# A change to a kernel

A Trainium2 kernel in raw Bass. Each change is traced through the code before it is run; then its result is given, and at the end why.

## The inputs

From the reference program:

~~~python
D_MODEL = 1024
BATCH = 1
SEQ = 256
DEPTH = 2
HEAD_DIM = 64
ROT_DIM = HEAD_DIM // 4
ROPE_THETA = 500000.0
EPS = 1e-6
NEG = -1e30
FORCE_SCORE = 1e9
Q_BLOCK = 128
DSA_HEADS = 8
DSA_WIDTH = DSA_HEADS * HEAD_DIM
DSA_KV_RANK = 128
IDX_HEADS = 4
IDX_DIM = 64
DSA_TOPK_MAX = 256
POOL_GROUPS = 4
POOL_WINDOWS = (2, 4, 8, 16)
POOL_WIDTH = 512
POOL_GDIM = POOL_WIDTH // POOL_GROUPS
NSA_HEADS = 8
NSA_KV_HEADS = 2
NSA_REP = NSA_HEADS // NSA_KV_HEADS
NSA_WIDTH = NSA_HEADS * HEAD_DIM
NSA_KV_COLS = 2 * NSA_KV_HEADS * HEAD_DIM
CMP_LEN = 32
CMP_STRIDE = 16
CMP_HIDDEN = 128
SEL_BLOCK = 64
SEL_N = 8
WINDOW = 256
D_FF = 2816
IN_SPLITS = (
    DSA_WIDTH,
    DSA_KV_RANK,
    IDX_HEADS * IDX_DIM,
    IDX_DIM,
    IDX_HEADS,
    POOL_WIDTH,
    NSA_WIDTH,
    NSA_KV_COLS,
    NSA_KV_COLS,
    NSA_KV_COLS,
    NSA_HEADS * 3,
    3 * D_MODEL,
)
N_IN = sum(IN_SPLITS)
kernel_name = "hybrid_dsa_pool_nsa_macaron"
_drawn_inputs = setup_inputs
def setup_inputs(seed: int = 0) -> dict:
    key = jax.random.key(seed)
    ks = jax.random.split(key, 32)
    def nrm(k, shape, scale):
        return jax.random.normal(k, shape, jnp.float32) * scale
    def gain(k, shape):
        return 1.0 + 0.05 * jax.random.normal(k, shape, jnp.float32)
    L, D, F = DEPTH, D_MODEL, D_FF
    start = jax.random.randint(ks[1], (BATCH, 1), 0, 1024)
    positions = (start + jnp.arange(SEQ, dtype=jnp.int32)[None, :]).astype(jnp.int32)
    return {
        "x": nrm(ks[0], (BATCH, SEQ, D), 1.0),
        "positions": positions,
        "ffn1_norm": gain(ks[2], (L, D)),
        "ffn1_gate": nrm(ks[3], (L, D, F), D ** -0.5),
        "ffn1_up": nrm(ks[4], (L, D, F), D ** -0.5),
        "ffn1_down": nrm(ks[5], (L, F, D), F ** -0.5),
        "mix_norm": gain(ks[6], (L, D)),
        "w_in": nrm(ks[7], (L, D, N_IN), D ** -0.5),
        "dsa_kv_norm": gain(ks[8], (L, DSA_KV_RANK)),
        "dsa_w_ukv": nrm(ks[9], (L, DSA_KV_RANK, 2 * HEAD_DIM), DSA_KV_RANK ** -0.5),
        "pool_w": nrm(ks[10], (L, POOL_GROUPS, POOL_GDIM, POOL_GDIM), POOL_GDIM ** -0.5),
        "pool_scale": gain(ks[11], (L, POOL_WIDTH)),
        "nsa_cmp_pos": nrm(ks[12], (L, 2, CMP_LEN, HEAD_DIM), 0.02),
        "nsa_cmp_w1": nrm(ks[13], (L, 2, CMP_LEN * HEAD_DIM, CMP_HIDDEN), (CMP_LEN * HEAD_DIM) ** -0.5),
        "nsa_cmp_w2": nrm(ks[14], (L, 2, CMP_HIDDEN, HEAD_DIM), CMP_HIDDEN ** -0.5),
        "proj_a": nrm(ks[15], (L, DSA_WIDTH, D), DSA_WIDTH ** -0.5),
        "proj_b": nrm(ks[16], (L, POOL_WIDTH, D), POOL_WIDTH ** -0.5),
        "proj_c": nrm(ks[17], (L, NSA_WIDTH, D), NSA_WIDTH ** -0.5),
        "w_out": nrm(ks[18], (L, D, D), D ** -0.5),
        "ffn2_norm": gain(ks[19], (L, D)),
        "ffn2_gate": nrm(ks[20], (L, D, F), D ** -0.5),
        "ffn2_up": nrm(ks[21], (L, D, F), D ** -0.5),
        "ffn2_down": nrm(ks[22], (L, F, D), F ** -0.5),
        "final_norm": gain(ks[23], (D,)),
    }
def setup_inputs(seed=0):
    import zlib
    import numpy as np
    out = dict(_drawn_inputs(seed))
    spreads = {}
    factors = {'dsa_kv_norm': 4.217, 'nsa_cmp_pos': 8.0}
    for name, (base, spread) in spreads.items():
        noise = np.random.default_rng([zlib.crc32(name.encode()), seed]).standard_normal(out[name].shape)
        drawn = base * np.exp(spread * noise) if base else spread * noise
        out[name] = __import__('jax').numpy.asarray(drawn.astype(out[name].dtype))
    for name, factor in factors.items():
        out[name] = (out[name] * factor).astype(out[name].dtype)
    return out
~~~

## The kernel

This version passes the check below. Parts that the changes do not touch are left out, as marked.

~~~python
import math
from contextlib import ExitStack
import numpy as np
import concourse.bass as bass
from concourse import mybir
F32 = mybir.dt.float32
F32R = mybir.dt.float32r
I32 = mybir.dt.int32
ALU = mybir.AluOpType
ACT = mybir.ActivationFunctionType
AX = mybir.AxisListType
P = 128
L, S, D, F = 2, 256, 1024, 2816
TOKS = S // P
KT = D // P
HD, HALF_ROT = 64, 8
# ... lines 17 to 20 left out
TOPK = min(256, S // 4)
N_CMP = (S - 32) // 16 + 1
# ... lines 23 to 29 left out
FI = F // FCH
# ... lines 31 to 35 left out
C_CKV, C_IK, C_IW, C_GATE = 0, 128, 192, 196
C_S = 220
C_IQ, C_KVC, C_KVS, C_KVW, C_QN, C_QD, C_U = 220, 476, 732, 988, 1244, 1756, 2268
# ... lines 39 to 45 left out
K_ID, K_FREQ = 0, 128
KC_FIRST = K_FREQ + HALF_ROT
K_CB, K_CMPB, K_VALID, K_BAND = (KC_FIRST + o for o in (0, 256, 288, 290))
# ... lines 49 to 61 stand in the diff
    kind, qt, _ = BATCHES[b]
    return N_CMP if kind == "cmp" else P * (qt + 1)
def heads_of(b):
    return 8 if BATCHES[b][0] == "cmp" else 4
# ... lines 66 to 74 stand in the diff
    names = ["ckv", "kv", "ik", "iq", "kd", "kvc", "ksw", "qn0", "qn1", "hid", "qd0", "qd1", "gelt", "cmpo"]
    names += turn_names(0)
# ... lines 77 to 83 stand in the diff
PER_BANK = [len(TURNS[0::2]), len(TURNS[1::2])]
def trunk(nc, x_in, pos_in, stream, small_in, w1_in, const_in, final_in, out):
    ctx = ExitStack()
    with ctx:
        def sb(name, shape, dt=F32):
            return ctx.enter_context(nc.sbuf_tensor(name, shape, dt))
        def sem(name):
            return ctx.enter_context(nc.semaphore(name))
        raw = [sb(f"raw{i}", [P, UNIT]) for i in range(RING)]
        whi = [sb(f"whi{i}", [P, UNIT], F32R) for i in range(RING)]
        wlo = [sb(f"wlo{i}", [P, UNIT], F32R) for i in range(RING)]
        x = sb("x", [P, TOKS, D])
        xhi = sb("xhi", [P, KT, S], F32R)
        xlo = sb("xlo", [P, KT, S], F32R)
        z = sb("z", [P, TOKS, ZC])
        gates = sb("gates", [P, TOKS, 3 * D])
        gain = z[:, 0, 0:D]
# ... lines 101 to 106 stand in the diff
        shared_q = sb("shared_q", [P, 2048])
        qnT = shared_q[:, 0:1024].rearrange("p (a t) -> p a t", a=4)
        qdT = shared_q[:, 1024:2048].rearrange("p (a t) -> p a t", a=4)
# ... lines 110 to 113 left out
        ikd = sb("ikd", [P, TOKS, 2, HD])
        kd = sb("kd", [P, TOKS, 2, HD])
        iqT = sb("iqT", [P, 2, S])
        oacc = iqT[:, :, :].rearrange("p a t -> p (a t)")
        ikT = sb("ikT", [P, S])
        kdT = sb("kdT", [P, S])
        kswT = sb("kswT", [P, 2, S])
        zkv = sb("zkv", [P, TOKS, P])
        ckvT = sb("ckvT", [P, S])
# ... lines 123 to 131 stand in the diff
        cos16, sin16 = trig[:, 0], trig[:, 1]
        rot = sb("rot", [P, 2, TOKS, 8, 16])
        stat = sb("stat", [P, 64])
        ss, ms, msh, rs, t0, t1, rs_half, rs_sq = (stat[:, 2 * i : 2 * i + 2] for i in range(8))
        sskv, kms, kmsh, rkv, kt0, kt1 = (stat[:, 16 + 2 * i : 18 + 2 * i] for i in range(6))
# ... lines 137 to 141 left out
        sig = sb("sig", [P, TOKS, 24])
        fac = sb("fac", [P, 8])
        windows = sm[:, 0 : 2 * 16 * 2 * N_CMP].rearrange("p (y k g n) -> p y k g n", y=2, k=16, g=2)
        ROWS = 2 * N_CMP
        hid_v, hid_t = oacc[0:ROWS, 0:256], oacc[0:ROWS, 256:512]
        gelT = oacc[:, 0 : 2 * ROWS].rearrange("p (y n) -> p y n", y=2)
        kcT = sb("kcT", [P, 16])
        vc = ikd[:, 0, :, :]
        posi = sb("posi", [P, TOKS], I32)
# ... lines 151 to 156 left out
        O = [bank("O0"), bank("O1")]
        ACC = [[SC[0], SC[1]], [O[0], O[1]]]
# ... lines 159 to 185 left out
        t_filled = sem("t_filled")
        t_drained = [sem("t_drained0"), sem("t_drained1")]
        t_hi_done = sem("t_hi_done")
# ... lines 189 to 198 stand in the diff
        shifted = sem("shifted")
        windows_done = sem("windows_done")
# ... lines 201 to 207 stand in the diff
        dve_step = sem("dve_step")
        pool_step = sem("pool_step")
        block = ctx.enter_context(nc.Block())
# ... lines 211 to 216 left out
            def then(self, ins, between=None):
                ins.then_inc(self.s, 1)
                self.n += 1
                if between:
                    between()
                self.eng.wait_ge(self.s, self.n)
        def filled(l, name):
            return l * len(TURNS) + TURN_AT[name] + 1
        def wait_drained(eng, l, *names, opening=None):
            last = [0, 0]
            for i in map(TURN_AT.get, names):
                last[i % 2] = max(last[i % 2], i // 2 + 1)
            if opening is not None:
                i = TURN_AT[opening]
                last[i % 2] = max(last[i % 2], i // 2)
            for b in range(2):
                if last[b]:
                    eng.wait_ge(t_drained[b], l * PER_BANK[b] + last[b])
# ... lines 235 to 253 left out
        BY_HALF = [(0, 0), (1, 0), (0, 1), (1, 1)]
# ... lines 255 to 259 left out
        MERGED_ORDER = BY_HALF
        @block.sync
        def _(sp):
# ... lines 263 to 267 left out
            load_unit(0, slice(0, 1))
# ... lines 269 to 284 left out
            for tok in range(TOKS):
                for half in range(2):
                    sl = slice(half * 512, half * 512 + 512)
                    sp.wait_ge(out_ready, 2 * tok + half + 1)
                    sp.dma_start(out_v[:, tok, sl], x[:, tok, sl]).then_inc(out_sent, 16)
            sp.wait_ge(out_sent, 16 * 2 * TOKS)
        @block.gpsimd
        def _(pool):
# ... lines 293 to 348 left out
            with pool.Fori(0, L) as l:
# ... lines 350 to 352 left out
                src = z[:, :, C_IK : C_IK + HD].unsqueeze(2).to_broadcast([P, TOKS, 2, HD])
                pool.tensor_copy(ikd[:, :, :, :], src).then_inc(roped, 1)
# ... lines 355 to 360 left out
                rope(zkv[:, :, 0:HD], 1, False)
                src = zkv[:, :, 0:HD].unsqueeze(2).to_broadcast([P, TOKS, 2, HD])
                pool.tensor_copy(kd[:, :, :, :], src).then_inc(roped, 1)
                pool.wait_ge(gz_drained, l * 24 + 6)
                rope(z[:, :, C_KVS : C_KVS + 128], 2, True)
                pool.wait_ge(roped, l * 8 + 5)
                rope(z[:, :, C_KVW : C_KVW + 128], 2, True)
# ... lines 368 to 372 left out
                for gg in range(4):
                    y_, g = gg // 2, gg % 2
                    for ko in range(2):
                        k = slice(8 * ko, 8 * ko + 8)
                        tokens = kvcT[:, gg, 16 * ko : 16 * ko + 16 * N_CMP].rearrange(
                            "p (n k two) -> p k n two", k=8, two=2)[:, :, :, 0]
                        posn = small[:, W_POS + 16 * y_ + 8 * ko : W_POS + 16 * y_ + 8 * ko + 8]
                        ins = pool.tensor_tensor(
                            windows[:, y_, k, g, :], tokens, posn.unsqueeze(2).to_broadcast([P, 8, N_CMP]), ALU.add)
# ... lines 382 to 387 left out
        def _(act):
            def round_unit(s):
                for c in range(0, UNIT, PART):
                    act.activation(whi[s][:, c : c + PART], raw[s][:, c : c + PART], ACT.Copy).then_inc(hi_done, 1)
# ... lines 392 to 403 left out
            def lift(l, which, tok):
# ... lines 405 to 407 left out
                for half in range(2):
                    act.wait_ge(xt_filled, v * 4 + 2 * tok + half + 1)
                    for k in range(4):
                        g = LIFT_GAIN[which] + half * 4 + k
                        act.activation(
                            xhi[:, half * 4 + k, tok * P : (tok + 1) * P], T[half][:, k * P : (k + 1) * P],
                            ACT.Copy, scale=small[:, g : g + 1],
                        ).then_inc(xhi_done, 1)
            def square(v, tok):
                if tok:
# ... lines 418 to 424 stand in the diff
                at = occ * (FFN_UNITS + MIX_UNITS)
                if occ == 0:
                    lift(l, 0, 0)
# ... lines 428 to 440 left out
                def turn_h(n, j=0):
                    act.wait_ge(ht_filled, n)
                    act.activation(hThi[j].rearrange("p k t -> p (k t)"), T[0][:, :], ACT.Copy).then_inc(ht_hi_done, 1)
# ... lines 444 to 467 left out
                last = FI - 1
                swish(o * FI + last, 0, None)
                turn_h(o * FI + last)
                split(l, at, 3 * last + 2)
                swish(o * FI + last, 1, l * LAYER_UNITS + last * RING + at)
                split(l, at, 3 * last + 3)
# ... lines 474 to 481 left out
            def mixer(l):
                at = FFN_UNITS
                act.wait_ge(rstd_done, lift_of(l, 1) + 1)
                def drain_z(f):
# ... lines 486 to 488 left out
                    act.activation(
                        z[:, tok, lo:hi], G[f % 2][:, 0 : hi - lo], ACT.Copy, scale=rs[:, tok : tok + 1]
# ... lines 491 to 497 left out
                def drain(name, dst, src, **kw):
                    act.wait_ge(t_filled, filled(l, name))
                    mark_drained(act.activation(dst, src, kw.pop("func", ACT.Copy), **kw), name)
                def relu(qt):
                    n = P * (qt + 1)
                    act.wait_ge(s_filled, l * (NB + 2) + qt + 1)
                    if qt:
                        act.wait_ge(index_summed, l * 2 + 1)
                    rl = sm[:, 0 : 4 * n].rearrange("p (a b n) -> p a b n", a=2, b=2)
# ... lines 507 to 510 left out
                        )
                    ins.then_inc(s_drained, 1)
                def exps(b):
# ... lines 514 to 530 stand in the diff
                        drain(
                            name, pT[0:rows, 4 * j : 4 * j + n, :].rearrange("p b q -> p (b q)"),
# ... lines 533 to 539 stand in the diff
                        turn_bank(name)[:, :].rearrange("p (k t) -> p k t", k=4), ACT.Copy,
# ... lines 541 to 546 stand in the diff
                for tok in range(TOKS):
# ... lines 548 to 554 stand in the diff
                split(l, at, 4)
                drain_z(3)
                drain("ckv", ckvT[:, :], turn_bank("ckv")[:, 0:S], scale=small[:, W_KVG : W_KVG + 1])
                split(l, at, 5)
                drain_z(4)
                drain("ik", ikT[:, :], turn_bank("ik")[:, 0:S])
# ... lines 561 to 565 left out
                drain("kd", kdT[:, :], turn_bank("kd")[:, 0:S])
                kvc = turn_bank("kvc")[:, :].rearrange("p (y t) -> p y t", y=2)
                act.wait_ge(t_filled, filled(l, "kvc"))
                act.activation(kvcT[0:HD, 0:4:2, :], kvc[0:HD], ACT.Copy)
                drain("kvc", kvcT[0:HD, 1:4:2, :], kvc[HD:P])
                wait_drained(act, l, "kvc")
                act.dma_start(kvcT[HD:P, :, 0 : S - 1], kvcT[0:HD, :, 1:S]).then_inc(shifted, 16)
# ... lines 573 to 599 left out
                act.wait_ge(t_filled, filled(l, "cmpo"))
                act.activation(kcT[:, 0:N_CMP], turn_bank("cmpo")[:, 0:N_CMP], ACT.Copy, scale=0.5)
                drain(
                    "cmpo", vc[0:N_CMP, :, :].rearrange("p g d -> p (g d)"), turn_bank("cmpo")[0:N_CMP, 64:192],
# ... lines 604 to 607 left out
                split(l, at, 13)
                for k in range(12):
                    c, tok = Z_CHUNKS + k // 2, k % 2
# ... lines 611 to 616 stand in the diff
                    if k < 2:
                        drain(
                            f"band{k}", pooledT[:, 2 * k : 2 * k + 2, :].rearrange("p g t -> p (g t)"),
                            turn_bank(f"band{k}")[:, :],
                        )
                    elif k < 4:
                        name = f"yb{k - 2}"
                        act.wait_ge(t_filled, filled(l, name))
                        for g in range(2):
                            gg = 2 * (k - 2) + g
                            ins = act.activation(
                                ybhi[:, gg, :], turn_bank(name)[:, g * S : (g + 1) * S], ACT.Copy,
                                scale=small[:, W_PSC + gg : W_PSC + gg + 1],
                            )
# ... lines 631 to 644 stand in the diff
                split_mg(1)
                split_mg(2)
                split(l, at, 31)
# ... lines 648 to 669 left out
        def _(dve):
# ... lines 671 to 681 left out
            def subtract_hi(s, part):
                c = slice(part * PART, (part + 1) * PART)
                dve.tensor_tensor(
                    wlo[s][:, c], raw[s][:, c], whi[s][:, c].bitcast(F32), ALU.subtract
                ).then_inc(lo_done, 1)
            def rsqrt(sumsq, m, mh, r, a, b, n, between=None):
                def then(ins):
                    steps.then(ins, between)
                then(dve.tensor_scalar(m, sumsq, 1.0 / n, EPS, ALU.mult, ALU.add))
                dve.tensor_scalar(r.bitcast(I32), m.bitcast(I32), -0.5, float(0x5F3759DF), ALU.mult, ALU.add)
                then(dve.tensor_scalar(mh, m, -0.5, None, ALU.mult))
                for _ in range(3):
                    then(dve.tensor_tensor(a, r, r, ALU.mult))
                    then(dve.tensor_tensor(b, a, mh, ALU.mult))
                    then(dve.scalar_tensor_tensor(r, b, 1.5, r, ALU.add, ALU.mult))
            def lift_tile(l, which, tok, kt):
                if kt % 4 == 0:
                    dve.wait_ge(xhi_done, lift_of(l, which) * 16 + tok * 8 + kt + 4)
                sl = slice(tok * P, (tok + 1) * P)
                g = LIFT_GAIN[which] + kt
                dve.scalar_tensor_tensor(
                    xlo[:, kt, sl], T[kt // 4][:, kt % 4 * P : (kt % 4 + 1) * P], small[:, g : g + 1],
                    xhi[:, kt, sl].bitcast(F32), ALU.mult, ALU.subtract,
# ... lines 705 to 724 left out
            def ffn(l, occ):
# ... lines 726 to 744 left out
                def x_update(tok):
# ... lines 746 to 749 left out
                    for half in range(2):
                        sl = slice(half * 512, half * 512 + 512)
# ... lines 752 to 770 left out
                last = FI - 1
                steps.restart()
                dve.wait_ge(ht_filled, o * FI + last)
# ... lines 774 to 789 left out
            def mixer(l):
                at = FFN_UNITS
                then = steps.then
                def index_scores(qt):
                    n = P * (qt + 1)
                    dve.wait_ge(s_drained, l * (NB + 2) + qt + 1)
                    w = work[:, qt, 0:n]
                    for hh in range(4):
                        r = sm[:, hh * n : (hh + 1) * n]
                        iw = z[:, qt, C_IW + hh : C_IW + hh + 1]
                        if hh == 0:
                            then(dve.tensor_scalar(w, r, iw, None, ALU.mult))
                        else:
                            ins = dve.scalar_tensor_tensor(w, r, iw, w, ALU.mult, ALU.add)
                            if hh == 3:
# ... lines 805 to 808 left out
                    then(dve.tensor_tensor(w, w, const[:, K_CB + S - n : K_CB + S], ALU.add))
# ... lines 810 to 817 left out
                def selection_bias():
# ... lines 819 to 822 left out
                    for qt in range(2):
                        n = P * (qt + 1)
                        w = work[:, qt, 0:n]
                        ins = dve.tensor_tensor(w, w, const[:, K_CB + S - n : K_CB + S], ALU.min)
                    then(ins)
                def mask_and_max(b):
                    kind, qt, _ = BATCHES[b]
                    n, nh = keys_of(b), heads_of(b)
                    w = 16 if kind == "cmp" else n
                    if kind == "cmp":
                        bias = const[:, K_CMPB + 16 * qt : K_CMPB + 16 * qt + n]
                    elif kind == "dsa":
                        bias = work[:, qt, 0:n]
                    else:
                        bias = const[:, K_CB + S - n : K_CB + S]
                    dve.wait_ge(s_filled, l * (NB + 2) + b + 3)
                    if b:
                        dve.wait_ge(exp_done, l * NB + b)
                    dve.memset(unread, 0.0)
                    for hh in range(nh):
                        ins = dve.tensor_tensor_reduce(
                            sm[:, hh * w : hh * w + n], SC[hh % 2][:, (hh // 2) * n : (hh // 2 + 1) * n], bias,
                            1.0, -3.4e38, ALU.add, ALU.max, rowmax[:, hh : hh + 1],
                        )
# ... lines 847 to 855 stand in the diff
                    if kind != "dsa":
                        j = ("cmp", "sel", "win").index(kind)
                        gate = sig[:, qt, 8 * j + 4 * g : 8 * j + 4 * g + nh]
                        if kind == "cmp":
                            then(dve.scalar_tensor_tensor(
# ... lines 861 to 884 stand in the diff
                        dst_lo[:, ks : ks + 4, sl], turn_bank(name)[:, :].rearrange("p (k t) -> p k t", k=4),
                        dst_hi[:, ks : ks + 4, sl].bitcast(F32), ALU.subtract), name)
                def gated(b_, branch, half, tok):
# ... lines 888 to 891 left out
                    own = gates[:, tok, branch * D + half * 512 : branch * D + half * 512 + 512]
                    total = gates[:, tok, D + half * 512 : D + half * 512 + 512]
                    dve.scalar_tensor_tensor(own, own, 1.0, G[tok][:, :], ALU.add, ALU.mult).then_inc(gp_drained, 1)
                    dve.wait_ge(gp_drained, l * 12 + f - 24 + 1)
                    if b_:
                        ins = dve.tensor_tensor(total, total, own, ALU.add)
# ... lines 898 to 902 left out
                then(dve.tensor_scalar(sig[:, :, :], sig[:, :, :], 0.5, 0.5, ALU.mult, ALU.add))
                dve.wait_ge(kv_squares, l * 2 + 2)
                rsqrt(sskv, kms, kmsh, rkv, kt0, kt1, P)
# ... lines 906 to 908 left out
                dve.wait_ge(t_filled, filled(l, "kv"))
                for tok in range(TOKS):
                    ins = dve.tensor_scalar(
                        zkv[:, tok, :], turn_bank("kv")[:, tok * P : (tok + 1) * P], rkv[:, tok : tok + 1], None, ALU.mult
# ... lines 913 to 922 left out
                dve.wait_ge(t_filled, filled(l, "hid"))
# ... lines 924 to 926 left out
                then(dve.tensor_scalar(hid_t, hid_t, 0.044715, 1.0, ALU.mult, ALU.add))
                dve.tensor_tensor(hid_t, hid_t, hid_v, ALU.mult).then_inc(gelu_inner, 1)
                split(l, at, 11)
                dve.wait_ge(gelu_tanh, l + 1)
                dve.scalar_tensor_tensor(hid_t, hid_t, 1.0, hid_v, ALU.add, ALU.mult).then_inc(gelu_done, 1)
# ... lines 932 to 943 stand in the diff
                        mask_and_max(k + LEAD)
                    if k < 8:
                        topk_round()
                    if 2 <= k < 4:
                        name = f"yb{k - 2}"
                        dve.wait_ge(t_hi_done, l * 10 + k - 1)
                        for g in range(2):
                            gg = 2 * (k - 2) + g
                            ins = dve.scalar_tensor_tensor(
                                yblo[:, gg, :], turn_bank(name)[:, g * S : (g + 1) * S],
                                small[:, W_PSC + gg : W_PSC + gg + 1], ybhi[:, gg, :].bitcast(F32),
                                ALU.mult, ALU.subtract)
# ... lines 956 to 976 stand in the diff
                def split_mg(j):
                    split_y(f"mg{j}", 7 + j, xhi, xlo, 4 * MERGED_ORDER[j][1])
                gated(2, 0, 0, 0)
# ... lines 980 to 988 left out
                def x_update(half, tok):
                    sl = slice(half * 512, half * 512 + 512)
                    wait_g(dve, l, 36 + 2 * half + tok)
                    dve.scalar_tensor_tensor(
                        x[:, tok, sl], G[tok][:, :], 0.5, x[:, tok, sl], ALU.mult, ALU.add
# ... lines 994 to 1015 left out
            rsqrt(ss, ms, msh, rs, t0, t1, D)
            dve.wait_ge(final_in_sem, 16)
            for tok in range(TOKS):
                for half in range(2):
                    sl = slice(half * 512, half * 512 + 512)
                    dve.scalar_tensor_tensor(
                        x[:, tok, sl], x[:, tok, sl], rs[:, tok : tok + 1], gain[:, sl], ALU.mult, ALU.mult
                    ).then_inc(out_ready, 1)
        @block.tensor
        def _(pe):
            def mm3(o, ahi, alo, bhi, blo, first, last):
                pe.matmul(o, ahi, bhi, start=first, stop=False)
                pe.matmul(o, ahi, blo, start=False, stop=False)
                return pe.matmul(o, alo, bhi, start=False, stop=last)
# ... lines 1030 to 1042 left out
            def gemm_half(o, tok, hi, lo, k0, s, n, first, last, unit=None, before=None):
                for k in range(4):
# ... lines 1045 to 1048 left out
                    sl = slice(tok * P, (tok + 1) * P)
# ... lines 1050 to 1054 left out
            def ffn(l, occ):
# ... lines 1056 to 1087 left out
                def down(n, base, u, first=False, between=None, turn=None):
                    s, j = u % RING, 1 if between else 0
                    pe.wait_ge(ht_lo_done, n)
                    for tok in range(TOKS):
                        sl = slice(tok * P, (tok + 1) * P)
# ... lines 1093 to 1124 left out
                last = FI - 1
# ... lines 1126 to 1129 left out
                down(o * FI + FI, l * LAYER_UNITS, at + 3 * last + 2, between=lift_between)
            def mixer(l):
                at = FFN_UNITS
                def chunk(c, tok):
# ... lines 1134 to 1136 left out
                    if c == 0:
# ... lines 1138 to 1140 left out
                        for kt in range(KT):
                            wait_lifted(l, 1, tok, kt)
                            sl = slice(tok * P, (tok + 1) * P)
                            w = slice(kt * n, (kt + 1) * n)
                            ins = mm3(
                                G[f % 2][:, 0:n], xhi[:, kt, sl], xlo[:, kt, sl], whi[s][:, w], wlo[s][:, w],
                                kt == 0, kt == KT - 1)
                    else:
                        for a in range(2):
                            u = 2 * c - 1 + a
                            ins = unit_gemm(f % 2, u, xhi, xlo, 4 * a, tok, a == 0, a == 1)
# ... lines 1152 to 1154 left out
                def unit_gemm(g, u, hi, lo, k0, tok, first, last):
                    def unit(part):
                        wait_part(l, at + u, part)
                    return gemm_half(
                        G[g], tok, hi, lo, k0, (at + u) % RING, 512, first, last, unit=None if tok else unit)
# ... lines 1160 to 1162 left out
                def turn(name, tiles, rows=P):
                    t = open_turn(name)
                    for n, src in enumerate(tiles):
                        ins = pe.transpose(t[0:rows, n * P : (n + 1) * P], src, ident)
                    ins.then_inc(t_filled, 1)
                def scores(si, qT, kT_, pairs, qt, n):
                    if si:
                        pe.wait_ge(s_drained, l * (NB + 2) + si)
                    for j, pr in enumerate(pairs):
                        for half in range(2):
                            rows = slice(half * HD, (half + 1) * HD)
                            ins = pe.matmul(
                                SC[half][:, j * n : (j + 1) * n], qT[rows, pr, qt * P : (qt + 1) * P], kT_[rows, 0:n],
                                start=True, stop=True)
                    ins.then_inc(s_filled, 1)
                def batch_scores(b):
                    kind, qt, g = BATCHES[b]
                    if b == 0:
                        wait_drained(pe, l, "qn0", "qn1", "ksw")
                    if kind == "cmp" and qt == 0:
                        wait_drained(pe, l, "cmpo")
                    if kind == "dsa" and qt == 0 and g == 0:
                        wait_drained(pe, l, "qd0", "qd1", "kd")
                    qT = qdT if kind == "dsa" else qnT
                    keys = {"sel": kswT[:, 0, :], "win": kswT[:, 1, :], "cmp": kcT, "dsa": kdT}[kind]
                    pairs = range(4) if kind == "cmp" else range(2 * g, 2 * g + 2)
                    scores(b + 2, qT, keys, pairs, qt, keys_of(b))
                def batch_turn(b):
# ... lines 1191 to 1220 stand in the diff
                    return [z[:, tok, col + P * pr : col + P * (pr + 1)] for pr in n for tok in range(TOKS)]
                chunk(0, 0)
# ... lines 1223 to 1228 left out
                turn("ckv", [z[:, tok, C_CKV : C_CKV + P] for tok in range(TOKS)])
# ... lines 1230 to 1235 left out
                ins.then_inc(t_filled, 1)
                wait_roped(2)
                turn("ik", [ikd[:, tok, :, :].rearrange("p a d -> p (a d)") for tok in range(TOKS)])
                chunk(2, 1)
                turn("iq", pairs_of(C_IQ, range(2)))
                chunk(3, 0)
                wait_roped(4)
                turn("kd", [kd[:, tok, :, :].rearrange("p a d -> p (a d)") for tok in range(TOKS)])
                turn("kvc", pairs_of(C_KVC, range(2)))
# ... lines 1245 to 1248 left out
                turn("ksw", pairs_of(C_KVS, [0]) + pairs_of(C_KVW, [0]))
                scores(1, iqT, ikT, range(2), 1, S)
                chunk(4, 0)
                wait_roped(7)
                turn("qn0", pairs_of(C_QN, [0, 1]))
                turn("qn1", pairs_of(C_QN, [2, 3]))
# ... lines 1255 to 1263 left out
                ins.then_inc(t_filled, 1)
                chunk(5, 0)
                wait_roped(8)
                turn("qd0", pairs_of(C_QD, [0, 1]))
                turn("qd1", pairs_of(C_QD, [2, 3]))
# ... lines 1269 to 1275 left out
                ins.then_inc(t_filled, 1)
                chunk(5, 1)
                t = open_turn("cmpo", "gelt")
                for g in range(2):
                    pe.matmul(
                        t[g * HD : (g + 1) * HD, 0:N_CMP], small[:, W_W2 : W_W2 + HD],
                        gelT[:, 0, g * N_CMP : (g + 1) * N_CMP], start=True, stop=True)
                for g in range(2):
                    ins = pe.matmul(
                        t[0:N_CMP, 64 + g * HD : 64 + (g + 1) * HD], gelT[:, 1, g * N_CMP : (g + 1) * N_CMP],
                        small[:, W_W2 + HD : W_W2 + 2 * HD], start=True, stop=True)
                ins.then_inc(t_filled, 1)
                batch_turn(0)
                batch_scores(1)
                for k in range(12):
# ... lines 1291 to 1294 left out
                    if k + LEAD < NB:
                        batch_scores(k + LEAD)
                    if k < 2:
# ... lines 1298 to 1300 left out
                        for g in range(2):
# ... lines 1302 to 1304 left out
                            pe.matmul(t[:, g * S : g * S + BAND0], u[0], band[:, 0:BAND0], start=g == 0, stop=False,
                                      skip_group_check=True)
                            ins = pe.matmul(t[:, g * S + P : (g + 1) * S], u[1], band[:, BAND0:BANDC], start=False,
                                            stop=True, skip_group_check=True)
                        ins.then_inc(t_filled, 1)
                    elif k < 4:
                        t = open_turn(f"yb{k - 2}", f"band{k - 2}")
                        for g in range(2):
                            gg = 2 * (k - 2) + g
                            ins = pe.matmul(
# ... lines 1315 to 1322 stand in the diff
                        if f < 26:
                            pe.wait_ge(gz_drained, l * 24 + f - 1)
                        else:
# ... lines 1326 to 1347 stand in the diff
                    pe.wait_ge(merged_done, l * 4 + j + 2)
                    turn(f"mg{j}", [gates[:, tok, D + half * 512 + k * P : D + half * 512 + (k + 1) * P] for k in range(4)])
                project(2, 1, xhi, xlo, 4, toks=[0])
                turn_mg(0)
                turn_mg(1)
                project(2, 1, xhi, xlo, 4, toks=[1])
                turn_mg(2)
                for n in range(2):
                    for tok in range(TOKS):
# ... lines 1357 to 1361 left out
                        for a in range(2):
# ... lines 1363 to 1365 left out
                            wait_drained(pe, l, f"mg{MERGED_ORDER.index((tok, a))}")
                            ins = unit_gemm(tok, u, xhi, xlo, 4 * a, tok, a == 0, a == 1)
# ... lines 1368 to 1385 left out
def _ffn_units(gate, up, down):
    units = []
    def gu(i):
        c = slice(i * FCH, (i + 1) * FCH)
# ... lines 1390 to 1399 left out
def _mix_units(w_in, pa, pb, pc, w_out):
# ... lines 1401 to 1403 left out
    cq = cq.reshape(D, 8, HD)[:, PAIRED].reshape(D, 512)
    gate = gate.reshape(D, 8, 3)[:, PAIRED].transpose(0, 2, 1).reshape(D, 24)
    pc = pc.reshape(8, HD, D)[PAIRED].reshape(512, D)
# ... lines 1407 to 1419 left out
def _constants():
# ... lines 1421 to 1424 left out
    ends = np.arange(N_CMP) * 16 + 31
    for qt in range(2):
        t = qt * P + r
        ok = ends[None, :] <= t[:, None]
        c[:, K_CMPB + 16 * qt : K_CMPB + 16 * qt + N_CMP] = np.where(ok, 0.0, NEG)
        c[:, K_VALID + qt] = ok.any(axis=1)
    for g, w in enumerate(WINDOWS):
        s, t = np.arange(S)[:, None], np.arange(S)[None, :]
# ... lines 1433 to 1439 left out
def kernel(x, positions, ffn1_norm, ffn1_gate, ffn1_up, ffn1_down, mix_norm, w_in,
           dsa_kv_norm, dsa_w_ukv, pool_w, pool_scale, nsa_cmp_pos, nsa_cmp_w1, nsa_cmp_w2,
           proj_a, proj_b, proj_c, w_out, ffn2_norm, ffn2_gate, ffn2_up, ffn2_down, final_norm):
    import concourse.bacc as _bacc
# ... lines 1444 to 1468 left out
        w1[l] = nsa_cmp_w1[l].reshape(2, 16, P, P).transpose(2, 0, 1, 3).reshape(P, W1C)
    units += [np.zeros((P, UNIT), np.float32)] * PAD_UNITS
    arrays = {
# ... lines 1472 to 1478 stand in the diff
        args.append(nc.dram_tensor(name, v.shape, mybir.dt.from_np(v.dtype), kind="ExternalInput").ap())
    args.append(nc.dram_tensor("out", (S, D), F32, kind="ExternalOutput").ap())
    trunk(nc, *args)
    r = _run(nc, [arrays], core_ids=[0])
    return r.results[0]["out"].reshape(1, S, D)
~~~

## The check

Each version is built for the chip and then run in the instruction-level simulator with its race detector on. The run must end, and the outputs must be finite and agree with the reference within bounds. A version can fail by a data race, a semaphore race, a deadlock, NaN or inf, wrong values, a read of memory that it has not written, or a refusal by the build. The simulator fills memory that was never written with NaN and refuses most reads of bytes that still belong to an earlier tile. The race detector takes semaphore waits and drains, with what follows from them, as order. Queue order serves between TensorE's matmuls and transposes, except in the row-tile case below; on another engine it does not order a compute instruction's write after an earlier compute instruction's read, whatever the distance. It also counts as data races, when nothing orders them, two engines on one PSUM bank and 32-partition quadrant, reads included; two matmuls from different row tiles of one tiling mode into one bank and quadrant; and two Pool instructions in which different Q7 cores both read or both write the same 16 partitions, the cores being counted from each operand's start partition. A wait on an engine's compute instruction covers its earlier compute instructions. Most reads of SBUF or PSUM bytes last written under another tensor's name are refused, padding included.

## Change 1, to the kernel above

~~~diff
--- before.py
+++ after.py
@@ -49,13 +49,11 @@
 BAND0 = P + max(WINDOWS)
 BANDC = BAND0 + P
 KC = K_BAND + len(WINDOWS) * BANDC
-BATCHES = (
-    [("sel", qt, g) for qt in range(2) for g in range(2)]
-    + [("win", qt, g) for qt in range(2) for g in range(2)]
-    + [("cmp", qt, 0) for qt in range(2)]
-    + [("dsa", qt, g) for qt in range(2) for g in range(2)]
-)
+def _nsa(qt):
+    return [("sel", qt, 0), ("sel", qt, 1), ("win", qt, 0), ("win", qt, 1), ("cmp", qt, 0)]
+BATCHES = _nsa(0) + _nsa(1) + [("dsa", qt, g) for qt in range(2) for g in range(2)]
 NB = len(BATCHES)
+BANK_END = {("nsa", 0): 5, ("nsa", 1): 10, ("dsa", 0): 12, ("dsa", 1): 14}
 LEAD = 2
 WARM_UP = 16
 def keys_of(b):
@@ -66,9 +64,8 @@
 def turns_of(b):
     kind, qt, _ = BATCHES[b]
     if kind == "cmp":
-        return [[(h, 0) for h in range(4)], [(h, 0) for h in range(4, 8)]]
-    blocks = [(h, kb) for h in range(4) for kb in range(qt + 1)]
-    return [blocks[i : i + 4] for i in range(0, len(blocks), 4)]
+        return [[(h, 0) for h in range(grp, 8, 2)] for grp in range(2)]
+    return [[(h, kb) for h in (0, 2, 1, 3)] for kb in range(qt + 1)]
 def turn_names(b):
     return [f"p{b}_{j}" for j in range(len(turns_of(b)))]
 def turn_order():
@@ -77,7 +74,7 @@
     extra = {0: ["band0"], 1: ["band1"], 2: ["yb0"], 3: ["yb1"]}
     for k in range(12):
         names += turn_names(k + 1) + extra.get(k, [])
-    names += ["yc0", "yc1"] + turn_names(13) + ["ya0", "ya1", "mg0", "mg1", "mg2", "mg3"]
+    names += turn_names(13) + ["mg0", "mg1", "mg2", "mg3"]
     return names
 TURNS = turn_order()
 TURN_AT = {n: i for i, n in enumerate(TURNS)}
@@ -101,6 +98,8 @@
         w1 = gates[:, :, :].rearrange("p t c -> p (t c)")[:, 0:W1C].rearrange("p (y k h) -> p y k h", y=2, k=16)
         ybhi = sb("ybhi", [P, 4, S], F32R)
         yblo = sb("yblo", [P, 4, S], F32R)
+        ychi = sb("ychi", [P, 4, S], F32R)
+        yclo = sb("yclo", [P, 4, S], F32R)
         small = sb("small", [P, W_SMALL])
         const = sb("const", [P, KC])
         ident = const[:, K_ID : K_ID + P]
@@ -123,9 +122,8 @@
         kvcT = sb("kvcT", [P, 4, S])
         pooledT = kvcT
         sm = sb("sm", [P, 1024])
-        probs = sb("probs", [P, 1024])
+        probs = [sb("probs0", [P, 1024]), sb("probs1", [P, 1024])]
         pT = sb("pT", [P, 8, P])
-        y = sb("y", [P, TOKS, 2, 512])
         work = sb("work", [P, TOKS, S])
         top8 = sb("top8", [P, TOKS, 8])
         trig = sb("trig", [P, 2, TOKS, 16])
@@ -189,10 +187,11 @@
         s_filled = sem("s_filled")
         s_drained = sem("s_drained")
         index_summed = sem("index_summed")
-        o_filled = sem("o_filled")
+        values_done = sem("values_done")
         o_drained = sem("o_drained")
         negmax_done = sem("negmax_done")
         exp_done = sem("exp_done")
+        weighed = sem("weighed")
         roped = sem("roped")
         kv_squares = sem("kv_squares")
         gate_tanh = sem("gate_tanh")
@@ -201,7 +200,6 @@
         gelu_inner = sem("gelu_inner")
         gelu_tanh = sem("gelu_tanh")
         gelu_done = sem("gelu_done")
-        y_done = sem("y_done")
         merged_done = sem("merged_done")
         out_ready = sem("out_ready")
         out_sent = sem("out_sent")
@@ -418,7 +416,7 @@
                     act.wait_ge(x_up, (v + 1) * 4)
                     act.wait_ge(squares_done, v * 2 + 1)
                 act.activation(
-                    probs[:, :], x[:, tok, :], ACT.Square, accum_out=ss[:, tok : tok + 1]
+                    probs[0][:, :], x[:, tok, :], ACT.Square, accum_out=ss[:, tok : tok + 1]
                 ).then_inc(squares_done, 1)
             def ffn(l, occ):
                 o = l * 2 + occ
@@ -514,17 +512,17 @@
                     n, nh = keys_of(b), heads_of(b)
                     w = 16 if n == N_CMP else n
                     act.wait_ge(negmax_done, l * NB + b + 1)
-                    if b:
-                        act.wait_ge(t_filled, filled(l, turn_names(b - 1)[-1]))
+                    if b >= 2:
+                        act.wait_ge(t_filled, filled(l, turn_names(b - 2)[-1]))
                     for hh in range(nh):
                         ins = act.activation(
-                            probs[:, hh * w : hh * w + n], sm[:, hh * w : hh * w + n], ACT.Exp,
+                            probs[b % 2][:, hh * w : hh * w + n], sm[:, hh * w : hh * w + n], ACT.Exp,
                             scale=0.125, bias=negmax[:, hh : hh + 1], accum_out=sums[b % 2][:, hh : hh + 1],
                         )
                     ins.then_inc(exp_done, 1)
                 def drain_probs(b):
                     if b:
-                        act.wait_ge(o_filled, l * NB + b)
+                        act.wait_ge(values_done, l * NB + b)
                     rows = N_CMP if BATCHES[b][0] == "cmp" else P
                     for j, name in enumerate(turn_names(b)):
                         n = len(turns_of(b)[j])
@@ -533,7 +531,7 @@
                             turn_bank(name)[0:rows, 0 : n * P],
                         )
                 def split_y(name, dst, ks):
-                    tok = int(name[-1]) if name[:2] in ("yc", "ya") else MERGED_ORDER[int(name[-1])][0]
+                    tok = MERGED_ORDER[int(name[-1])][0]
                     act.wait_ge(t_filled, filled(l, name))
                     act.activation(
                         dst[:, ks : ks + 4, tok * P : (tok + 1) * P],
@@ -541,6 +539,12 @@
                     ).then_inc(t_hi_done, 1)
                 def split_mg(j):
                     split_y(f"mg{j}", xhi, 4 * MERGED_ORDER[j][1])
+                def split_o(branch, tok, dst, ks):
+                    act.wait_ge(values_done, l * NB + BANK_END[branch, tok])
+                    act.activation(
+                        dst[:, ks : ks + 4, tok * P : (tok + 1) * P],
+                        O[tok][:, :].rearrange("p (k t) -> p k t", k=4), ACT.Copy,
+                    ).then_inc(t_hi_done, 1)
                 for f in range(3):
                     drain_z(f)
                 act.wait_ge(gz_drained, l * 24 + 3)
@@ -548,7 +552,7 @@
                     if tok:
                         act.wait_ge(kv_squares, l * 2 + 1)
                     act.activation(
-                        probs[:, 0:P], z[:, tok, C_CKV : C_CKV + P], ACT.Square, accum_out=sskv[:, tok : tok + 1]
+                        probs[0][:, 0:P], z[:, tok, C_CKV : C_CKV + P], ACT.Square, accum_out=sskv[:, tok : tok + 1]
                     ).then_inc(kv_squares, 1)
                 act.activation(sig[:, :, :], z[:, :, C_GATE : C_GATE + 24], ACT.Tanh, scale=0.5).then_inc(gate_tanh, 1)
                 split(l, at, 3)
@@ -611,6 +615,8 @@
                     if tok:
                         split(l, at, 2 * c + 2)
                     drain_gate(c, tok)
+                    if k in (5, 10):
+                        split_o("nsa", k // 10, ychi, 0)
                     drain_probs(k + 1)
                     if k + LEAD < NB:
                         exps(k + LEAD)
@@ -631,14 +637,12 @@
                         ins.then_inc(t_hi_done, 1)
                     if tok:
                         split(l, at, 2 * c + 3)
-                for j in range(2):
-                    split_y(f"yc{j}", xhi, 0)
+                split_o("dsa", 0, xhi, 4)
                 split(l, at, 26)
                 drain_probs(13)
                 split(l, at, 27)
+                split_o("dsa", 1, xhi, 4)
                 split(l, at, 28)
-                for j in range(2):
-                    split_y(f"ya{j}", xhi, 4)
                 split(l, at, 29)
                 split(l, at, 30)
                 split_mg(0)
@@ -847,9 +851,10 @@
                     ins.then_inc(s_drained, 1)
                     dve.wait_ge(s_drained, l * (NB + 2) + b + 3)
                     dve.tensor_scalar(negmax[:, 0:nh], rowmax[:, 0:nh], -0.125, None, ALU.mult).then_inc(negmax_done, 1)
-                def drain_o(b):
+                def weigh(b):
                     kind, qt, g = BATCHES[b]
-                    nh = heads_of(b)
+                    n, nh = keys_of(b), heads_of(b)
+                    w = 16 if kind == "cmp" else n
                     f = fac[:, 0:nh]
                     dve.wait_ge(exp_done, l * NB + b + 1)
                     then(dve.reciprocal(f, sums[b % 2][:, 0:nh]))
@@ -861,24 +866,16 @@
                                 f, f, const[:, K_VALID + qt : K_VALID + qt + 1], gate, ALU.mult, ALU.mult))
                         else:
                             then(dve.tensor_tensor(f, f, gate, ALU.mult))
-                    dve.wait_ge(o_filled, l * NB + b + 1)
-                    src = O[b % 2][:, 0 : nh * HD].rearrange("p (h d) -> p h d", d=HD)
-                    fb = f.unsqueeze(2).to_broadcast([P, nh, HD])
-                    branch = 0 if kind == "dsa" else 1
-                    dst = y[:, qt, branch, 256 * g : 256 * g + nh * HD].rearrange("p (h d) -> p h d", d=HD)
-                    if kind in ("dsa", "sel"):
-                        dve.tensor_tensor(dst, src, fb, ALU.mult).then_inc(o_drained, 1)
-                    else:
-                        tmp = oacc[:, 0 : nh * HD].rearrange("p (h d) -> p h d", d=HD)
-                        dve.tensor_tensor(tmp, src, fb, ALU.mult).then_inc(o_drained, 1)
-                        dve.wait_ge(o_drained, l * NB + b + 1)
-                        ins = dve.tensor_tensor(dst, dst, tmp, ALU.add)
-                        if kind == "cmp":
-                            ins.then_inc(y_done, 1)
-                        else:
-                            then(ins)
+                    p = probs[b % 2][:, 0 : nh * w].rearrange("p (h k) -> p h k", k=w)[:, :, 0:n]
+                    dve.tensor_tensor(p, p, f.unsqueeze(2).to_broadcast([P, nh, n]), ALU.mult).then_inc(weighed, 1)
+                def split_o(n_hi, tok, dst_hi, dst_lo, ks):
+                    dve.wait_ge(t_hi_done, l * 10 + n_hi)
+                    sl = slice(tok * P, (tok + 1) * P)
+                    dve.tensor_tensor(
+                        dst_lo[:, ks : ks + 4, sl], O[tok][:, :].rearrange("p (k t) -> p k t", k=4),
+                        dst_hi[:, ks : ks + 4, sl].bitcast(F32), ALU.subtract).then_inc(o_drained, 1)
                 def split_y(name, n_hi, dst_hi, dst_lo, ks):
-                    tok = int(name[-1]) if name[:2] in ("yc", "ya") else MERGED_ORDER[int(name[-1])][0]
+                    tok = MERGED_ORDER[int(name[-1])][0]
                     dve.wait_ge(t_hi_done, l * 10 + n_hi)
                     sl = slice(tok * P, (tok + 1) * P)
                     mark_drained(dve.tensor_tensor(
@@ -932,12 +929,15 @@
                 mask_and_max(0)
                 split(l, at, 12)
                 mask_and_max(1)
+                weigh(0)
                 split(l, at, 13)
                 for k in range(12):
                     c, tok = Z_CHUNKS + k // 2, k % 2
                     if tok:
                         split(l, at, 2 * c + 2)
-                    drain_o(k)
+                    weigh(k + 1)
+                    if k in (5, 10):
+                        split_o(3 + k // 10, k // 10, ychi, yclo, 0)
                     if k == 8:
                         selection_bias()
                     if k + LEAD < NB:
@@ -956,21 +956,18 @@
                         mark_drained(ins, name)
                     if tok:
                         split(l, at, 2 * c + 3)
-                for j in range(2):
-                    split_y(f"yc{j}", 3 + j, xhi, xlo, 0)
+                weigh(13)
+                split_o(5, 0, xhi, xlo, 4)
                 gated(0, 1, 0, 0)
                 gated(0, 1, 0, 1)
                 split(l, at, 26)
-                drain_o(12)
                 gated(0, 1, 1, 0)
                 gated(0, 1, 1, 1)
                 split(l, at, 27)
-                drain_o(13)
+                split_o(6, 1, xhi, xlo, 4)
                 gated(1, 2, 0, 0)
                 gated(1, 2, 0, 1)
                 split(l, at, 28)
-                for j in range(2):
-                    split_y(f"ya{j}", 5 + j, xhi, xlo, 4)
                 gated(1, 2, 1, 0)
                 gated(1, 2, 1, 1)
                 split(l, at, 29)
@@ -1191,30 +1188,37 @@
                     n = keys_of(b)
                     w = 16 if n == N_CMP else n
                     bw = min(n, P)
-                    pe.wait_ge(exp_done, l * NB + b + 1)
+                    pe.wait_ge(weighed, l * NB + b + 1)
                     for j, name in enumerate(turn_names(b)):
                         turn(
-                            name, [probs[:, hh * w + kb * P : hh * w + kb * P + bw] for hh, kb in turns_of(b)[j]],
+                            name,
+                            [probs[b % 2][:, hh * w + kb * P : hh * w + kb * P + bw] for hh, kb in turns_of(b)[j]],
                             rows=bw)
                 def batch_values(b):
                     kind, qt, g = BATCHES[b]
-                    if b >= 2:
-                        pe.wait_ge(o_drained, l * NB + b - 1)
+                    opens = g == 0 and kind in ("sel", "dsa")
+                    if opens and b >= 10:
+                        pe.wait_ge(o_drained, l * 4 + qt + 1)
                     wait_drained(pe, l, *turn_names(b))
-                    for j, name in enumerate(turn_names(b)):
-                        for n, (hh, kb) in enumerate(turns_of(b)[j]):
-                            grp = hh % 2
+                    for kb in range(1 if kind == "cmp" else qt + 1):
+                        for grp in range(2):
+                            rows = slice(grp * HD, (grp + 1) * HD)
                             if kind == "cmp":
-                                lhs, rhs, last = pT[0:N_CMP, 4 * j + n, :], vc[0:N_CMP, grp, :], True
-                            else:
-                                v = {
-                                    "sel": z[:, kb, C_KVS + 128 + HD * grp : C_KVS + 128 + HD * (grp + 1)],
-                                    "win": z[:, kb, C_KVW + 128 + HD * grp : C_KVW + 128 + HD * (grp + 1)],
-                                    "dsa": zkv[:, kb, HD:P],
-                                }[kind]
-                                lhs, rhs, last = pT[:, 4 * j + n, :], v, kb == qt
-                            ins = pe.matmul(O[b % 2][:, hh * HD : (hh + 1) * HD], lhs, rhs, start=kb == 0, stop=last)
-                    ins.then_inc(o_filled, 1)
+                                ins = pe.matmul(
+                                    O[qt][rows, :], vc[0:N_CMP, grp, :],
+                                    pT[0:N_CMP, 4 * grp : 4 * grp + 4, :].rearrange("p h q -> p (h q)"),
+                                    start=False, stop=True, skip_group_check=True)
+                                continue
+                            v = {
+                                "sel": z[:, kb, C_KVS + 128 + HD * grp : C_KVS + 128 + HD * (grp + 1)],
+                                "win": z[:, kb, C_KVW + 128 + HD * grp : C_KVW + 128 + HD * (grp + 1)],
+                                "dsa": zkv[:, kb, HD:P],
+                            }[kind]
+                            p = pT[:, 4 * kb + 2 * grp : 4 * kb + 2 * grp + 2, :].rearrange("p h q -> p (h q)")
+                            ins = pe.matmul(
+                                O[qt][rows, 256 * g : 256 * (g + 1)], v, p, start=opens and kb == 0,
+                                stop=kind == "dsa" and kb == qt, skip_group_check=True)
+                    ins.then_inc(values_done, 1)
                 def wait_roped(n):
                     pe.wait_ge(roped, l * 8 + n)
                 def pairs_of(col, n):
@@ -1315,8 +1319,6 @@
                                 t[:, g * S : (g + 1) * S], small[:, W_POOL + gg * P : W_POOL + (gg + 1) * P],
                                 pooledT[:, gg, :], start=True, stop=True)
                         ins.then_inc(t_filled, 1)
-                def y_tiles(branch, tok):
-                    return [y[:, tok, branch, k * P : (k + 1) * P] for k in range(4)]
                 def project(b_, half, hi, lo, k0, toks=range(TOKS)):
                     for tok in toks:
                         f = 24 + 4 * b_ + 2 * half + tok
@@ -1326,22 +1328,15 @@
                             pe.wait_ge(gp_drained, l * 12 + f - 25)
                         ins = unit_gemm(tok, 23 + 2 * b_ + half, hi, lo, k0, tok, True, True)
                         ins.then_inc(unit_used if tok else g_filled, 1)
-                pe.wait_ge(y_done, l * 2 + 2)
-                turn("yc0", y_tiles(1, 0))
-                turn("yc1", y_tiles(1, 1))
                 wait_drained(pe, l, "yb0", "yb1")
                 project(0, 0, ybhi, yblo, 0)
                 batch_values(12)
                 batch_turn(13)
                 project(0, 1, ybhi, yblo, 0)
                 batch_values(13)
-                wait_drained(pe, l, "yc0", "yc1")
-                project(1, 0, xhi, xlo, 0)
-                pe.wait_ge(o_drained, l * NB + NB)
-                turn("ya0", y_tiles(0, 0))
-                turn("ya1", y_tiles(0, 1))
-                project(1, 1, xhi, xlo, 0)
-                wait_drained(pe, l, "ya0", "ya1")
+                project(1, 0, ychi, yclo, 0)
+                project(1, 1, ychi, yclo, 0)
+                pe.wait_ge(o_drained, l * 4 + 4)
                 project(2, 0, xhi, xlo, 4)
                 def turn_mg(j):
                     tok, half = MERGED_ORDER[j]
@@ -1472,7 +1467,7 @@
         "x_in": x.reshape(S, D), "pos_in": positions.reshape(TOKS, P).T, "stream": np.stack(units), "small_in": small,
         "w1_in": w1, "const_in": _constants(), "final_in": final_norm,
     }
-    nc = _bacc.Bacc("TRN2", target_bir_lowering=False, num_devices=1)
+    nc = _bacc.Bacc("TRN2", target_bir_lowering=False, num_devices=1, dynamic_dma_scratch_size=4096)
     args = []
     for name, v in arrays.items():
         arrays[name] = v = np.ascontiguousarray(v)
~~~

### Trace

1. Diff, hunk by hunk.
   - `BATCHES`: reordered to five NSA batches for qt 0, five for qt 1, then four dsa. NB stays 14; `BANK_END` is new.
   - `turns_of`: head order within a turn changes. cmp is split by parity, the others by kb with heads 0,2,1,3.
   - `turn_order`: yc0, yc1, ya0, ya1 are removed from the T-bank sequence.
   - Buffers: `ychi`, `yclo` (4 KiB per partition each) and a second `probs` (4 KiB) are added; `y` (8 KiB) goes.
   - Semaphores: `o_filled` becomes `values_done`, `weighed` is new, `y_done` goes.
   - ACT: `probs[0]` serves the squares; `exps` uses `probs[b % 2]` and waits on turns of b-2; `split_o` reads the O banks.
   - DVE: `drain_o` becomes `weigh` (scales probs in place) plus `split_o`; `weigh(0)` is placed before `split(l, at, 13)`.
   - PE: `batch_turn` waits on `weighed`; `batch_values` writes transposed outputs into `O[qt]`; the y turns go.
   - Build: `dynamic_dma_scratch_size=4096`.

2. Batch order and heads. For sel at qt 1, turn kb holds heads 0,2,1,3 in pT slots 4kb to 4kb+3. `pT[:, 4 * kb + 2 * grp : 4 * kb + 2 * grp + 2, :]` takes heads 0,2 for grp 0 and 1,3 for grp 1, and the columns `256 * g : 256 * (g + 1)` are pair blocks 2g and 2g+1. For cmp, turn grp holds heads grp, grp+2, grp+4, grp+6, which fill all four column blocks. Rows 64*grp upward hold the head's dims, so block k is the transposed 128-column slice k of the old `y`. Layout agrees.

3. Do the accumulation flags hold in `O[qt]`? Batch 0 (sel, g=0) has start at kb=0 for both row halves. By the Trainium skill's PSUM page, that clears the bits of the whole bank on the quadrants written: 0 and 1 for grp 0, 2 and 3 for grp 1. Batch 1 (g=1) comes without start into columns 256:512, finds clear bits and overwrites. Batches 2, 3 and 4 then add. At qt 1, kb=1 has start False and adds. The dsa batches open again at b=10 and 12. Sums are right.

4. Who frees O before it is reopened? `split_o` on DVE increments `o_drained` four times a layer: nsa 0, nsa 1, dsa 0, dsa 1. Batch 10 waits for l*4+1 and batch 12 for l*4+2, which match. Before `project(2, 0, ...)` PE waits l*4+4, so the next layer's reopening follows every drain. ACT reads `O[0]` after `values_done` 5, while batch 5 writes `O[1]`; DVE reads after `t_hi_done`. No bank is shared by two engines there.

5. `t_hi_done` counts. yb0 and yb1 give 1 and 2 at k=2,3. `split_o` gives 3 at k=5, 4 at k=10, then 5 and 6; mg uses 7+j. DVE's `3 + k // 10` gives 3 and 4, and the later calls pass 5 and 6. Consistent.

6. probs reuse. `exps(b)` for b>=2 waits for the last turn of b-2. That turn waited on `weighed`, so PE's read and DVE's in-place write both precede it, and the `sums[b % 2]` read too. Closed by `act.wait_ge(t_filled, filled(l, turn_names(b - 2)[-1]))`.

7. Is the scale order legal, and does `fac` survive? In the loop, `mask_and_max(k + LEAD)` stands between two weighs while k + 2 < 14, and DVE waits there on its own `s_drained`, which covers the earlier read of `fac`. Between `weigh(0)` and `weigh(1)` no such wait is printed; the answer rests on where ACT runs `exps(1)`, and lines 604 to 607 are left out. Left open.

8. Startup of the batch pipeline: does anything PE needs come after something DVE needs from PE? PE in queue order: `batch_turn(0)`, then `batch_scores(1)`, then the loop over k. The first now begins with `pe.wait_ge(weighed, l * NB + b + 1)`, which for l=0, b=0 is weighed >= 1. The only increment of `weighed` is the last instruction of DVE's `weigh`, so `weigh(0)` must have run.

9. DVE in program order: `mask_and_max(0)`, `split(l, at, 12)`, `mask_and_max(1)`, `weigh(0)`. `mask_and_max(1)` has `dve.wait_ge(s_filled, l * (NB + 2) + b + 3)`, which is s_filled >= 4. `scores` increments `s_filled` once per call. The index calls are si 0 and 1, `batch_scores(0)` is si 2 and makes 3, so 4 needs `batch_scores(1)`.

10. Could the fourth count come from elsewhere? `scores` with si=3 is called only by `batch_scores(1)`, since `scores(b + 2, ...)` numbers it, and the wait of 3 in `mask_and_max(0)` confirms the numbering. In the printed PE stream that call stands after `batch_turn(0)`. An engine's stream does not pass a waiting instruction here: the PE reorder window in the Trainium skill's TensorE page pulls only LDWEIGHTS ahead, while matmuls stay in program order.

11. So PE stops in `batch_turn(0)` on weighed >= 1; DVE stops in `mask_and_max(1)` on s_filled >= 4; each increment lies behind the other's wait. Before the change PE waited there on `exp_done` >= 1, which needs only `mask_and_max(0)` and ACT's `exps(0)`, so the same place had no cycle.

12. Does the steady loop have the same fault? There DVE runs `weigh(k + 1)` and then `mask_and_max(k + LEAD)`, so at k=0 batch 1 is weighed before the scores of batch 2 are awaited. That order is sound. Only the prologue has `mask_and_max(1)` ahead of `weigh(0)`.

13. Space. `ychi`, `yclo` and the extra probs add 12 KiB and `y` gives back 8 KiB, a net 4 KiB per partition, with the DMA scratch size set to 4096. The full total cannot be formed from the printed lines, so no refusal is shown.

14. Weighing. The cycle of steps 8 to 11 is met in the first layer's mixer on every schedule, before any O bank is written. The open `fac` question in step 7 concerns a `weigh(1)` that is never reached. The forecast is a hang, with PE waiting on `weighed` and DVE on `s_filled`.

Verdict before the run: it deadlocks (chance of passing: 3 in 100).

### Result

The version deadlocked.

~~~text
DeadlockException: Deadlock detected!
simulate(): machine quiescent with 11 timeline(s) still parked — deadlock:
  Core 0: PE waits for DVE, DVE waits for PE.
  The program has branches, so an instruction said to be still to come may never run.
  Core 0: PE is stuck at I-3995 (EventSemaphore, just before kernel.py:1163): weighed (Sem141) is 0 and must be >= 1. DVE I-1944 (TensorTensor, kernel.py:870) would add 1, but comes 13 instructions after I-5749, where DVE is stuck; 13 more instructions would add to it.
  Core 0: DVE is stuck at I-5749 (FusedRegOps, just before kernel.py:845): s_filled (Sem134) is 3 and must be >= 4. PE I-3719 (Matmult, kernel.py:1171) adds 1 on each pass of its loop, and PE is stuck in that loop at I-3995; 15 more instructions would add to it.
  Core 0: SP is stuck at I-81 (EventSemaphore, just before kernel.py:262): hi_done (Sem103) is 98 and must be >= 100. ACT I-397 (Activation, kernel.py:389) adds 1 on each pass of its loop, and ACT is stuck in
~~~

## Trying a fix

Steps 8 to 11 of the trace found this. In the message, PE stands at `weighed` 0, needing 1 (`batch_turn(0)`), and DVE at `s_filled` 3, needing 4 (`mask_and_max(1)`). SP's `hi_done` line (98 of 100) and the cut ACT line are likely downstream. `weigh(0)` must come first.

~~~diff
--- before.py
+++ after.py
@@ -929,6 +929,6 @@
                 mask_and_max(0)
                 split(l, at, 12)
+                weigh(0)
                 mask_and_max(1)
-                weigh(0)
                 split(l, at, 13)
                 for k in range(12):
~~~

`weigh(0)` waits for `exp_done` 1, which `mask_and_max(1)` already requires, so no new dependency arises. PE then turns batch 0 and issues `batch_scores(1)`. The `s_drained` wait in `mask_and_max(1)` now also separates the read of `fac` from its rewrite in `weigh(1)`, closing step 7's question. What remains is anything the hang hid: shared O banks, the cmp matmuls, bank order in left-out lines. The layout and counts appear sound. Chance of passing: 82 in 100.

The patched version passed the check.

The pass confirms that the hang is gone and that no second fault lay behind it in the simulator; the patched version was not run on a chip. The swap cures the fault and adds no wait. It gives up only the place of `mask_and_max(1)` ahead of the weighing. PE's `batch_scores(1)` could instead precede `batch_turn(0)`, but that would leave `fac` without a printed wait between its two weighings.

## Why change 1 failed

The rule comes from the code: each engine meets its waits in program order, so two streams stop for good when each needed increment lies behind the other's wait. A chip would hang too, since the semaphores and streams are the same; the Trainium skill's page on debugging hangs names unsatisfiable semaphore waits as a cause.

The trace in hindsight. Steps 8 to 11 decided it, and they hold. Step 7 left `fac` between `weigh(0)` and `weigh(1)` open because of left-out lines; the first result does not settle it for the failing order, which never reaches `weigh(0)`. In the patched version `mask_and_max(1)` stands between the two, and its wait on DVE's own `s_drained` covers the earlier read of `fac`. Step 13 formed no total; the failing version reached the simulator and the patched version passed, so the build did not refuse for space. The words "before any O bank is written" in step 14 go further than the printed lines: `ACC` names `O[0]` and `O[1]` too, and its uses are left out. What holds is that the cycle is met before `batch_values` writes them; the forecast does not need more.

To carry over. When a consumer's wait moves from one producer's semaphore to a new step on another engine, walk both streams through prologue, loop and tail: on its own engine the new step must stand before any wait that depends, directly or through another engine, on what the consumer issues after its wait.
